# A change to a kernel

A Trainium2 kernel in raw Bass. Each change is traced through the code before it is run; then its result is given, and at the end why.

## The inputs

From the reference program:

~~~python
D_MODEL = 1024
BATCH = 1
SEQ = 512
DEPTH = 1
PLE_DIM = 256
HEAD_DIM = 64
A_Q_HEADS = 8
A_KV_HEADS = 2
A_GROUP = A_Q_HEADS // A_KV_HEADS
A_WINDOW = 128
B_HEADS = 8
B_PATTERNS = ((128, 1), (512, 4), (2048, 16))
N_HEADS_TOTAL = A_Q_HEADS + B_HEADS
A_Q = A_Q_HEADS * HEAD_DIM
A_KV = A_KV_HEADS * HEAD_DIM
B_W = B_HEADS * HEAD_DIM
D_IN = A_Q + 2 * A_KV + 3 * B_W
D_MIX = A_Q + B_W
D_FF = 2816
NUM_BUCKETS = 32
MAX_DISTANCE = 2048
BLOCK = 128
EPS = 1e-6
NEG_INF = -1e30
DEPTH_2 = 2
CTX_LEN = 256
GRID_W = 64
FOURIER_WIDTH = D_MODEL // 4
N_FOURIER_HEADS = 4
FOURIER_HEAD_DIM = FOURIER_WIDTH // N_FOURIER_HEADS
V_HEAD_DIM = 64
QK_NOPE_DIM = 64
QK_ROPE_DIM = 32
QK_HEAD_DIM = QK_NOPE_DIM + QK_ROPE_DIM
N_MLA_HEADS = (D_MODEL - FOURIER_WIDTH) // V_HEAD_DIM
MLA_WIDTH = N_MLA_HEADS * V_HEAD_DIM
Q_LORA_RANK = 384
KV_LORA_RANK = 128
MIX_WIDTH = FOURIER_WIDTH + MLA_WIDTH
IN_PROJ_WIDTH = FOURIER_WIDTH + Q_LORA_RANK + KV_LORA_RANK + QK_ROPE_DIM
def setup_inputs(seed=0):
    out = dict(first_inputs(seed))
    for name, value in second_inputs(seed + 1).items():
        if name != "x":
            out[name + "_2"] = value
    return out
def setup_inputs(seed=0):
    import zlib
    import numpy as np
    out = dict(_drawn_inputs(seed))
    spreads = {}
    factors = {'sinks': 8.0,
     'ffn2_pre_g': 2.878,
     'ffn2_post_g': 4.119,
     'ple_pre_g': 5.462,
     'ctx_2': 7.904,
     'c_ctx_2': 2.847,
     'b_ada_2': 3.662,
     'g_mix_2': 8.0,
     'b_fourier_2': 8.0,
     'g_q_a_2': 8.0,
     'w_q_b_2': 3.04,
     'g_kv_a_2': 8.0,
     'g_ffn_2': 8.0,
     'b_dw_2': 8.0,
     'g_final_2': 2.829}
    for name, (base, spread) in spreads.items():
        noise = np.random.default_rng([zlib.crc32(name.encode()), seed]).standard_normal(out[name].shape)
        drawn = base * np.exp(spread * noise) if base else spread * noise
        out[name] = __import__('jax').numpy.asarray(drawn.astype(out[name].dtype))
    for name, factor in factors.items():
        out[name] = (out[name] * factor).astype(out[name].dtype)
    return out
~~~

## The kernel

This version passes the check below. Parts that the changes do not touch are left out, as marked.

~~~python
from contextlib import ExitStack
import math
import numpy as np
import concourse.bass as bass
from concourse import mybir
F32 = mybir.dt.float32
F32R = mybir.dt.float32r
ALU = mybir.AluOpType
ACT = mybir.ActivationFunctionType
AX_X = mybir.AxisListType.X
P = 128
D = 1024
KD = D // P
TL, TC = 512, 256
# ... lines 15 to 25 left out
MLA_H, NOPE, ROPE = 12, 64, 32
MLA_SCALE = (NOPE + ROPE) ** -0.5
NMOD = 48
# ... lines 29 to 65 left out
class Cols:
    def __init__(self):
        self.at, self.n = {}, 0
    def add(self, name, tiles):
        self.at[name] = self.n
        self.n += tiles
# ... lines 72 to 80 left out
class Role:
    def __init__(self, sem, primed=0):
        self.sem, self.n, self.primed = sem, primed, primed
# ... lines 84 to 87 left out
class Span:
    def __init__(self, sem, base):
        self.sem, self.base = sem, base
    def on(self, k):
        v = self.base + k + 1
        return self.sem, max(v, 0) if isinstance(v, int) else v
# ... lines 94 to 103 left out
def build(nc, d):
    ctx = ExitStack()
    with ctx:
# ... lines 107 to 109 left out
        def sb(name, shape, dt=F32, at=None):
            size = int(np.prod(shape[1:])) * 4
            if at is None:
                at = place["next"]
                place["next"] += (size + 31) // 32 * 32
                assert place["next"] <= top, name
            return nc.alloc_sbuf_tensor_at(name, shape, dt, offset=at)
        KB = 1024
# ... lines 118 to 120 left out
        mod = sb("mod", [P, 2, NMOD, 2])
        gains = sb("gains", [P, 2, 2, 2, KD])
# ... lines 123 to 130 left out
        cx = sb("cx", [P, KD, TC])
# ... lines 132 to 136 left out
        XN = place["next"]
        xnh = sb("xnh", [P, KD, TL], F32R)
        xnl = sb("xnl", [P, KD, TL], F32R)
        HM = place["next"]
        hmh = sb("hmh", [P, KF, TL], F32R)
        hml = sb("hml", [P, KF, TL], F32R)
        SH = place["next"]
# ... lines 144 to 152 left out
        rstd = sb("rstd", [P, TL], at=SH)
        tmp = sb("tmp", [P, 2, TL], at=SH + 2 * KB)
        nt = dict(sq=sb("nt_sq", [P, 4, TL], at=HM + 60 * KB), rstd=rstd, tmp=tmp)
        nt_r2 = dict(nt, rstd=r2)
        fsb = sb("fsb", [P, 4, TL], at=XN)
        pn_ffn = dict(sq=sb("pf_sq", [P, 4, TL], at=XN + 8 * KB), rstd=rstd, tmp=tmp)
        pn_hm = dict(sq=sb("ph_sq", [P, 4, TL], at=HM + 48 * KB), rstd=rstd, tmp=tmp)
        f_hm = sb("f_hm", [P, KD, TL], at=HM + 72 * KB)
# ... lines 161 to 169 left out
        kh = sb("kh", [P, 10, TL], F32R, at=HM + 32 * KB)
        kl = sb("kl", [P, 10, TL], F32R, at=HM + 52 * KB)
        vh = sb("vh", [P, 4, 6 * 192], F32R, at=HM + 72 * KB)
        vl = sb("vl", [P, 4, 6 * 192], F32R, at=HM + 90 * KB)
        vt1 = sb("vt1", [P, TL], at=AR)
        sp = [sb(f"sp{i}", [P, 1280], at=at) for i, at in enumerate((AR, HM + 108 * KB))]
# ... lines 176 to 181 stand in the diff
        q2 = sb("q2", [96, MLA_H, TL], at=HM)
        k2 = sb("k2", [96, MLA_H, TL + TC], at=HM + 24 * KB)
        v2 = sb("v2", [P, 6, MLA_H * HD], at=HM + 60 * KB)
        qst2 = sb("qst2", [96, 2, TL], at=HM + 78 * KB)
        p2 = sb("p2", [P, 2, TL + TC], at=HM + 82 * KB)
        pt2 = sb("pt2", [P, 2, TL + TC], at=SH)
# ... lines 188 to 201 left out
        ps = ctx.enter_context(nc.psum_tensor("ps", [P, 8, TL], F32))
# ... lines 203 to 211 left out
        s_block2 = sem("block2_loads")
# ... lines 213 to 234 left out
        def col(name, n=0):
            return cols[:, bass.ds(COLS.at[name] + n, 1)]
# ... lines 237 to 255 left out
        def ring_act(e, base, n, evac=lambda j, i: None):
            def step(j, i):
                e.wait_ge(*used.on(base + BODY * i + j))
                evac(j, i)
                split_hi(e, base + j + HL, i)
            units(e, n, BODY, step)
        def ring_dve(e, base, n, evac=lambda j, i: None):
# ... lines 263 to 278 left out
        def dense(e, out, w, acts, T, kb=KD, wait_k=None):
# ... lines 280 to 295 left out
        class Setup:
            LOADS = 6
            def __init__(self):
                self.const = r["const"].span(4)
                self.negs = r["negs"].span(1)
                self.silu = r["silu_c"].span(1)
                self.first = None
                self.mm, self.relx = r["tab_mm"].span(1), r["relx"].span(1)
                self.tsb = r["tab_sb"].span(1)
# ... lines 305 to 346 left out
            def pe(self, e):
                e.wait_ge(*self.const.on(3))
# ... lines 349 to 357 left out
            def dve(self, e):
                self.wait(e)
                for s in range(RAW):
                    for n in range(4 * s, 4 * s + 4):
                        self.first.dve_scaled(e, n)
                    split_lo(e, s)
            def dve_rest(self, e):
                for s in range(RAW, HL):
                    split_lo(e, s)
                e.tensor_scalar(negs[:], negs[:], -1.0, None, ALU.mult).then_inc(self.negs.sem, 1)
        class Norm:
            def __init__(self, srcs, ready, T, dim, t, gain=None, shift=None, outs=None, plain=None, bank=4, order=None):
# ... lines 370 to 381 left out
            def act_squares(self, e, first=0, last=None):
                for n in range(first, self.n if last is None else last):
                    self.ready(e, n)
                    if n >= 4:
                        e.wait_ge(*self.ss.on(n - 4))
                    e.activation(self.t["sq"][:, n % 4, 0:self.T], self.srcs[n], ACT.Square).then_inc(self.sq.sem, 1)
            def pe_stats(self, e, first=0, last=None):
                for n in range(first, self.n if last is None else last):
                    e.wait_ge(*self.sq.on(n))
                    e.matmul(ps[:, self.bank, 0:self.T], ones[:], self.t["sq"][:, n % 4, 0:self.T], start=n == 0,
                             stop=n == self.n - 1, skip_group_check=True).then_inc(self.ss.sem, 1)
            def act_std(self, e, half=False):
                e.wait_ge(*self.ss.on(self.n - 1))
                f = 4.0 if half else 1.0
                e.activation(self.t["rstd"][:, 0:self.T], ps[:, self.bank, 0:self.T], ACT.Sqrt,
                             scale=f / self.dim, bias=eps[:, int(half):int(half) + 1]).then_inc(self.std.sem, 1)
            def dve_rstd(self, e):
                e.wait_ge(*self.std.on(0))
                e.reciprocal(self.t["rstd"][:, 0:self.T], self.t["rstd"][:, 0:self.T]).then_inc(self.rs.sem, 1)
            def act_scaled(self, e, first=0, last=None):
                for at in range(first, self.n if last is None else last):
                    n = self.order[at]
                    self.ready(e, n)
                    e.activation(self.outs[0][:, n, :], self.srcs[n], ACT.Copy, scale=self.gain(n)).then_inc(self.hi.sem, 1)
                    if at >= 4:
                        e.wait_ge(*self.ss.on(at - 4))
                    e.activation(self.t["sq"][:, at % 4, :], self.srcs[n], ACT.Square).then_inc(self.sq.sem, 1)
            def dve_scaled(self, e, at):
                n = self.order[at]
                e.wait_ge(*self.hi.on(at))
                e.scalar_tensor_tensor(out=self.outs[1][:, n, :], in0=self.srcs[n], scalar=self.gain(n),
                                       in1=self.outs[0][:, n, :].bitcast(F32), op0=ALU.mult,
                                       op1=ALU.subtract).then_inc(self.out.sem, 1)
            def act_hi(self, e):
                for n in range(self.n):
# ... lines 417 to 438 stand in the diff
                    e.scalar_tensor_tensor(out=self.plain[:, n, 0:self.T], in0=self.srcs[n], scalar=self.gain(n),
                                           in1=self.t["rstd"][:, 0:self.T], op0=ALU.mult,
                                           op1=ALU.mult).then_inc(self.out.sem, 1)
        class Modulation:
            def __init__(self, l):
                self.l, self.first = l, take("ada", NMOD)
                self.prod, self.prod_d = r["prod"].span(NMOD), r["prod_d"].span(NMOD)
                self.acc = r["mod_acc"].span(2 * NMOD)
                self.mod, self.gain = r["mod"].span(1), r["gain"].span(4)
            def pool(self, e):
                e.wait_ge(*setup.silu.on(0))
                def tile(j, i):
                    a = 2 * i + j
                    e.wait_ge(ada_full[j], 16 * (self.first // 2 + 1) + 16 * i)
                    e.wait_ge(*self.acc.on(2 * a - 2))
                    e.tensor_tensor(prod[:], ada[:, j, :], silu_c[:, 0, :], ALU.mult).then_inc(self.prod.sem, 1)
                units(e, NMOD, 2, tile)
            def dve(self, e, a, slot):
                e.wait_ge(*self.prod.on(a))
                e.tensor_tensor(ada[:, slot, :], ada[:, slot, :], silu_c[:, 1, :], ALU.mult).then_inc(self.prod_d.sem, 1)
            def act(self, e, a, slot):
                for v, (done, p_) in enumerate(((self.prod, prod[:]), (self.prod_d, ada[:, slot, :]))):
                    e.wait_ge(*done.on(a))
                    e.activation(p_, p_, ACT.Copy, accum_out=mod[:, self.l, bass.ds(a, 1), v]).then_inc(self.acc.sem, 1)
            def finish(self, e):
                e.wait_ge(*self.acc.on(2 * NMOD - 1))
                l, c = self.l, COLS.at[f"b_ada{self.l}"]
                e.tensor_tensor(mod[:, l], mod[:, l], cols[:, c:c + NMOD].unsqueeze(2).broadcast_to([P, NMOD, 2]),
                                ALU.add).then_inc(self.mod.sem, 1)
                e.wait_ge(*self.mod.on(0))
                for st in range(2):
                    for w, (g0, g) in enumerate(((8, "g_mix"), (32, "g_ffn"))):
                        c = COLS.at[f"{g}{l}"]
                        e.scalar_tensor_tensor(out=gains[:, l, st, w, :], in0=mod[:, l, g0:g0 + KD, st], scalar=1.0,
                                               in1=cols[:, c:c + KD], op0=ALU.add, op1=ALU.mult) \
                            .then_inc(self.gain.sem, 1)
        class Tiles:
            def __init__(self, units_):
                self.units = units_
            def on(self, n):
# ... lines 479 to 492 stand in the diff
                if host is not None:
                    self.host, host.guest = host, self.norm
            def act(self, e):
                if self is first_pre:
                    setup.act_rest(e)
                    self.norm.act_std(e)
                    return setup.act_conditioning(e)
                if self.late:
                    self.norm.act_scaled(e)
# ... lines 502 to 508 stand in the diff
            def pe(self, e):
                if self is first_pre:
                    setup.pe_rest(e)
                if self.late:
# ... lines 513 to 515 left out
                if not self.tiles:
                    e.wait_ge(*self.host.out.on(KD - 1))
            def dve(self, e):
                if self is first_pre:
                    setup.dve_rest(e)
                if self.stats:
                    self.norm.dve_rstd(e)
                if self.tiles and not self.late:
# ... lines 524 to 532 stand in the diff
                self.out = Tiles([(on_dve, order.index(n)) for n in range(KD)])
            def act(self, e):
                self.norm.act_squares(e, self.early)
                self.norm.act_std(e, self.half)
            def add(self, e, n):
                at = self.order.index(n)
                e.wait_ge(*self.upd.on(at))
                e.tensor_tensor(x[:, n, :], x[:, n, :], self.norm.t["tmp"][:, at % 2, :], ALU.add) \
                    .then_inc(self.out.units[n][0].sem, 1)
# ... lines 542 to 560 stand in the diff
        class GateUp:
            def __init__(self, T, pre, conv=None, mods=None):
                self.T, self.pre, self.xn, self.conv, self.mods = T, pre, pre.out, conv, mods
                if pre.late:
# ... lines 565 to 571 left out
            def pe(self, e):
# ... lines 573 to 584 left out
                if self.pre.late:
                    def first(j, i):
# ... lines 587 to 632 left out
            def dve(self, e):
                T = self.T
                def make_h(m, q, val):
                    e.wait_ge(*self.sil.on(m))
                    e.wait_ge(*self.h_lo.on(m - 2))
                    if self.conv is None:
                        e.tensor_tensor(hbuf[:, q, 0:T], sil[:, 0:T], val, ALU.mult).then_inc(self.h.sem, 1)
                    else:
                        e.scalar_tensor_tensor(out=hbuf[:, q, 0:T], in0=val, scalar=col(f"b_dw{self.conv}", m + KF),
                                               in1=sil[:, 0:T], op0=ALU.add, op1=ALU.mult).then_inc(self.h.sem, 1)
                def lo(m, q):
                    e.wait_ge(*self.h_hi.on(m))
                    dst = (slice(None), bass.ds(m, 1), slice(0, T))
                    e.tensor_tensor(hml[dst].rearrange("p a t -> p (a t)"), hbuf[:, q, 0:T],
                                    hmh[dst].rearrange("p a t -> p (a t)").bitcast(F32),
                                    ALU.subtract).then_inc(self.h_lo.sem, 1)
                def conv(j, m, q):
# ... lines 650 to 652 left out
                    for k, (o, s, w) in enumerate(((slice(1, T), slice(0, T - 1), f"w_dw0{l}"),
# ... lines 654 to 656 left out
                        e.scalar_tensor_tensor(out=y[:, q, o], in0=ps[:, j, s], scalar=col(w, m + off), in1=y[:, q, o],
                                               op0=ALU.mult, op1=ALU.add).then_inc(dn.sem, 1)
                def step(j, i):
# ... lines 660 to 663 left out
                    if j % 2 == 1:
                        if self.conv is None:
                            e.tensor_tensor(up[:], ps[:, j, :], r2[:], ALU.mult).then_inc(self.us.sem, 1)
# ... lines 667 to 676 left out
                    else:
                        if self.conv is None:
                            e.wait_ge(*self.sil.on(m - 1))
                            e.tensor_tensor(gate[:], ps[:, j, :], r2[:], ALU.mult).then_inc(self.gs.sem, 1)
# ... lines 681 to 686 left out
        class Down:
            guest = None
            SH = KF // 2
            def __init__(self, T, gu, stream=None, gate=None, x_role=None):
# ... lines 691 to 705 left out
            def bank(self, n):
# ... lines 707 to 751 left out
            def update(self, e, hf):
                xs, T = self.stream
# ... lines 754 to 773 left out
        class Ffn:
            def __init__(self, l, pre_gain, post_gain, ready, post, order=tuple(range(KD))):
# ... lines 776 to 783 left out
                srcs = [fsb[:, n, :] if n < 4 else ps[:, n - 4, :] for n in range(KD)]
                self.post = down.post = PostNorm(srcs, f_ready, pn_ffn, lambda n: col(post_gain, n), True, 4, order)
            def pe(self, e):
                self.pre.pe(e)
                self.gu.pe(e)
                self.down.pe(e)
                self.post.pe(e)
            def act(self, e):
                self.pre.act(e)
                self.gu.act(e)
                self.down.act(e)
                self.post.act(e)
            def dve(self, e):
                self.pre.dve(e)
                self.gu.dve(e)
                self.down.dve(e)
                self.post.dve(e)
            def pool(self, e):
                self.gu.pool(e)
        class Attention:
            def __init__(self, heads, tt, tiles, q, k, v, qst, p, pt, mix, dk, scale, ready, q0=0, kslot=None,
# ... lines 805 to 933 left out
            def act(self, e):
                n = self.heads * self.tt
                for u in range(n + 2):
                    if u >= 2:
                        self.copy_rest(e, u - 2)
                    if u < n:
                        self.exponents(e, u)
        class MixTurn:
            def __init__(self, mix, n, tt, outs, ready):
                self.mix, self.n, self.tt = mix, n, tt
                self.outs, self.ready = outs, ready
                self.mm, self.hi, self.out = r["mt_mm"].span(n), r["mt_hi"].span(n), r["mt"].span(n)
# ... lines 946 to 953 left out
            def act(self, e):
                T = self.tt * P
                for c in range(self.n):
                    e.wait_ge(*self.mm.on(c))
                    e.activation(self.outs[0][:, c, 0:T], ps[:, c % 4, 0:T], ACT.Copy).then_inc(self.hi.sem, 1)
            def dve(self, e):
                T = self.tt * P
                for c in range(self.n):
                    e.wait_ge(*self.hi.on(c))
                    e.tensor_tensor(self.outs[1][:, c, 0:T], ps[:, c % 4, 0:T],
                                    self.outs[0][:, c, 0:T].bitcast(F32), ALU.subtract).then_inc(self.out.sem, 1)
        class Mixer1:
            EARLY, N, H, STEPS = 5, len(IN1), 16, 18
            BANKS = ((7,), (5,), (2,), (7,), (5,), (2,), (5,), (7,), (2, 5), (2, 5), (7, 5), (7, 5), (7,), (5,), (7,), (7,),
# ... lines 968 to 971 left out
            def __init__(self, xn):
# ... lines 973 to 998 left out
            def order(self, h):
# ... lines 1000 to 1004 left out
            def keys(self, h, qt):
                first = max(qt - 1, 0) if h < 8 else 0
                return first, (qt + 1 - first) * P
            def s_ap(self, h, qt):
                _, n = self.keys(h, qt)
                bank, at = (qt // 2, 256 * (qt % 2)) if h < 8 else ((1, 384), (2, 0), (1, 0), (0, 0))[qt]
# ... lines 1011 to 1014 left out
            def st(self, what, h, qt):
# ... lines 1016 to 1047 left out
            def scores(self, e, h):
# ... lines 1049 to 1055 left out
                for u, qt, bank_done in self.order(h):
                    if h > 0:
                        e.wait_ge(*self.cmb.on(bank_done - 4))
                    first, n = self.keys(h, qt)
# ... lines 1060 to 1064 left out
            def turn(self, e, h):
# ... lines 1066 to 1073 left out
                for b, width in enumerate(self.PT_GROUPS[b_head]):
                    if h > 0 and b < len(self.PT_GROUPS[int(h - 1 >= 8)]):
                        e.wait_ge(*self.lo.on(self.group(h - 1, b)))
                    for kt in range(4):
                        if not lo_col <= at[kt] < lo_col + width:
                            continue
                        for qt in range(kt, 4 if b_head else min(kt + 2, 4)):
                            first, _ = self.keys(h, qt)
# ... lines 1082 to 1086 left out
            def values(self, e, h):
                b_head, side = int(h >= 8), h % 2
# ... lines 1089 to 1126 left out
            def act_in(self, e, s):
                kind, j = IN1[s]
                e.wait_ge(*used.on(self.base + s))
                bank = self.BANKS[s][0]
# ... lines 1131 to 1197 left out
            def dve_in(self, e, s):
                kind, j = IN1[s]
                e.wait_ge(*used.on(self.base + s))
                bank, hi0 = self.BANKS[s][0], self.hi0[s]
# ... lines 1202 to 1208 left out
                elif kind == "k":
                    for side in range(2):
                        a = slice(HD * side, HD * side + HD)
                        e.wait_ge(*self.in_hi.on(hi0 + 2 * side + 1))
                        for half in range(2):
                            e.scalar_tensor_tensor(out=kl[HD * half:HD * half + HD, 2 * j + side, :], in0=ps[a, bank, :],
                                                   scalar=col("b_in", 8 + j)[a], in1=kh[a, 2 * j + side, :].bitcast(F32),
                                                   op0=ALU.add, op1=ALU.subtract).then_inc(self.in_lo.sem, 1)
# ... lines 1217 to 1224 left out
            def combine(self, e, h):
# ... lines 1226 to 1228 left out
                for u, qt, bank_done in self.order(h):
                    first, n = self.keys(h, qt)
                    at, g0 = self.p_at(h, qt), (3 - qt + first) * P
                    e.wait_ge(*self.S.on(bank_done))
                    e.tensor_tensor_reduce(out=sp[h % 2][:, at:at + n], in0=self.s_ap(h, qt), in1=strip[h % 2][:, g0:g0 + n],
                                           scale=-0.125, scalar=negs[:, h:h + 1], op0=ALU.add, op1=ALU.min,
                                           accum_out=self.st(0, h, qt)).then_inc(self.cmb.sem, 1)
# ... lines 1236 to 1238 left out
            def turned_lo(self, e, h):
                lo_col = 0
                for b, width in enumerate(self.PT_GROUPS[int(h >= 8)]):
                    e.wait_ge(*self.hi.on(self.group(h, b)))
                    e.tensor_tensor(self.pt(h, 1, lo_col, width), ps[:, 3 + b, 0:width],
                                    self.pt(h, 0, lo_col, width).bitcast(F32), ALU.subtract) \
                        .then_inc(self.lo.sem, 1)
# ... lines 1246 to 1271 left out
            def pool(self, e):
# ... lines 1273 to 1281 left out
                for h in range(self.H):
                    e.wait_ge(*self.rinv.on(h))
                    for qt in range(4):
                        _, n = self.keys(h, qt)
                        p_ = sp[h % 2][:, self.p_at(h, qt):self.p_at(h, qt) + n]
                        e.tensor_scalar(p_, p_, stat[:, 2, h % 2, qt:qt + 1], None, ALU.mult).then_inc(self.scl.sem, 1)
                    if h + 2 < 8:
                        self.sink_columns(e, h + 2)
        class OutProj:
            guest = post = None
            def __init__(self, T, acts, ready, stream=None, gate=None, x_role=None):
                self.T, self.acts, self.ready, self.stream, self.gate = T, acts, ready, stream, gate
                self.base = take("slabs", KD)
                self.out = r["ev_a"].span(KD) if gate is None else r[x_role].span(KD)
# ... lines 1296 to 1327 left out
            def dve(self, e):
                if self.gate is None:
                    return ring_dve(e, self.base, KD)
                xs, T = self.stream
                def evac(j, i):
                    n = BODY * i + j
                    xa = xs[:, bass.ds(n, 1), 0:T].rearrange("p a t -> p (a t)")
                    e.scalar_tensor_tensor(out=xa, in0=ps[:, j, 0:T], scalar=self.gate(n), in1=xa, op0=ALU.mult,
                                           op1=ALU.add).then_inc(self.out.sem, 1)
                ring_dve(e, self.base, KD, evac)
                if self.guest is not None:
# ... lines 1339 to 1345 stand in the diff
                self.sg, self.y = r["sg"].span(KD), r["y"].span(KD)
                self.p_hi, self.p_lo = r["p_hi"].span(1), r["p_lo"].span(1)
            def pe(self, e):
                for n in range(KD):
# ... lines 1350 to 1352 left out
                    if n == 0:
                        dense_and_sums(e, ps[:, 0, :], slab(self.base), self.pre).then_inc(used.sem, 1)
# ... lines 1355 to 1360 stand in the diff
                    for n in range(4):
                        e.wait_ge(*self.gs.on(4 + n))
# ... lines 1363 to 1368 left out
            def act(self, e):
                e.wait_ge(*self.mods.gain.on(3))
                for dst, src in ((cx, d["ctxT"]), (rope, d["rope"])):
                    e.dma_start(dst[:], src).then_inc(s_block2, 16)
                e.dma_start(p_raw[:], d["pT"]).then_inc(s_pload, 16)
                for n in range(KD):
                    e.wait_ge(*self.gs.on(n))
                    e.activation(sg[:, n, :], sg[:, n, :], ACT.Sigmoid).then_inc(self.sg.sem, 1)
                    split_hi(e, self.base + n + HL)
# ... lines 1378 to 1383 stand in the diff
                for n in range(KD):
                    e.wait_ge(*used.on(self.base + n))
                    e.tensor_tensor(sg[:, n, :], ps[:, n % 4, :], r2[:], ALU.mult).then_inc(self.gs.sem, 1)
                    split_lo(e, self.base + n + HL)
# ... lines 1388 to 1394 stand in the diff
                        else:
# ... lines 1396 to 1405 stand in the diff
                self.first = 0 if full else 5
                self.fin_hi, self.fin = r["fin_hi"].span(self.tt if full else 0), r["fin"].span(self.tt if full else 0)
# ... lines 1408 to 1410 left out
            def cq_ready(self, e, c):
                e.wait_ge(*self.cq.on(c if self.full else 0))
            def pe(self, e):
                T, acts = self.T, (xnh, xnl)
                by_k = lambda kb: e.wait_ge(*self.xn.on(kb))
                for k in range(self.first, 7):
                    s = self.base + k - self.first
                    e.wait_ge(*lo_done.on(s))
                    w = slab(s)
                    if k < 2:
# ... lines 1421 to 1427 left out
                    else:
                        if self.full:
# ... lines 1430 to 1437 stand in the diff
                    if k == 1:
                        for t in range(self.tt):
                            e.activation(finh[:, t, :], ps[:, t, 0:256], ACT.Copy).then_inc(self.fin_hi.sem, 1)
# ... lines 1441 to 1446 stand in the diff
                    s = self.base + k - self.first
                    e.wait_ge(*used.on(s))
                    if k == 1:
                        for t in range(self.tt):
                            e.wait_ge(*self.fin_hi.on(t))
# ... lines 1452 to 1457 stand in the diff
                    rotary_add(e, out, 0, T, self.rot, 0, self.kr)
                else:
# ... lines 1460 to 1464 left out
        def rotary(e, out, bank, slot, T, rot):
            e.tensor_tensor(rt2[64:96, slot, 0:T], ps[96:128, bank, 0:T], rope[96:128, 0:T], ALU.mult).then_inc(rot.sem, 1)
            e.tensor_tensor(out, ps[64:96, bank, 0:T], rope[64:96, 0:T], ALU.mult).then_inc(rot.sem, 1)
        def rotary_add(e, out, slot, T, rot, n, done):
            e.wait_ge(*rot.on(n + 1))
            e.tensor_tensor(out, out, rt2[64:96, slot, 0:T], ALU.add).then_inc(done.sem, 1)
        class Fourier:
            def __init__(self, l, T, inp, nq, nkv):
# ... lines 1473 to 1478 left out
            def pe(self, e):
                T, tt = self.T, self.tt
                e.wait_ge(*self.inp.fin.on(tt - 1))
                e.wait_ge(*self.inp.kr.on(0))
# ... lines 1483 to 1554 left out
        class NormOnly:
            def __init__(self, norm):
                self.norm = norm
            def act(self, e):
                self.norm.act_squares(e)
                self.norm.act_std(e)
                self.norm.act_hi(e)
            def pe(self, e):
                self.norm.pe_stats(e)
            def dve(self, e):
                self.norm.dve_rstd(e)
                self.norm.dve_tiles(e)
        class QProj:
            def __init__(self, T, norm, rotate, four):
                self.T, self.norm, self.rotate, self.four = T, norm, rotate, four
                self.base = take("slabs", MLA_H // 2)
                self.a = r["ev_a"].span(MLA_H)
                self.v = r["q_add"].span(MLA_H if rotate else 0)
                self.rot = r["rot"].span(2 * MLA_H if rotate else 0)
# ... lines 1574 to 1610 left out
        class KVProj:
            guest = None
            def __init__(self, T, norm, key0, after=None):
                self.T, self.tt, self.norm, self.key0, self.after = T, T // P, norm, key0, after
                self.base = take("slabs", 2)
                n = MLA_H // 2 + self.tt
                self.vt = r["vt"].span(self.tt)
                self.a, self.v = r["ev_a"].span(n), r["ev_d"].span(n)
            def pe(self, e):
                T = self.T
                e.wait_ge(*self.norm.out.on(0))
                if self.after is not None:
                    e.wait_ge(*self.after.a.on(MLA_H - 1))
                    if self.after.rotate:
                        e.wait_ge(*self.after.rot.on(2 * MLA_H - 1))
# ... lines 1626 to 1638 left out
                for t in range(self.tt):
                    last = MLA_H // 2 + t - 2 if t >= 2 else (5 if t == 0 else 3)
                    e.wait_ge(*self.a.on(last))
                    e.wait_ge(*self.v.on(last))
# ... lines 1643 to 1686 left out
        class Final:
            def __init__(self, ready):
                self.norm = Norm([x[:, n, :] for n in range(KD)], ready, TL, D, nt, lambda n: col("g_final", n),
                                 plain=yout)
# ... lines 1691 to 1697 left out
            def pe(self, e):
                self.norm.pe_stats(e)
            def dve(self, e):
                self.norm.dve_rstd(e)
                self.norm.dve_plain(e)
# ... lines 1703 to 1709 stand in the diff
                self.norm = NormOnly(nk)
                self.kv = KVProj(TC, nk, TL)
            def pe(self, e):
                self.pre.pe(e)
                self.inp.pe(e)
                self.norm.pe(e)
                self.kv.pe(e)
            def act(self, e):
                self.pre.act(e)
                self.inp.act(e)
                self.norm.act(e)
                self.inp.act_spread(e)
                self.kv.act(e)
            def dve(self, e):
                self.pre.dve(e)
                self.inp.dve(e)
# ... lines 1726 to 1735 stand in the diff
                          lambda n: col(f"g_q{l}", n), zero, (cnh, cnl))
                nk = Norm([cq[:, 3, 0:T]], lambda e, n: inp.cq_ready(e, 3), T, P, nt2, lambda n: col(f"g_kv{l}", n),
                          zero, (cnh[:, 3:4, :], cnl[:, 3:4, :]), bank=7)
                four = self.four = Fourier(l, T, inp, nq, nk)
                qp = self.qp = QProj(T, nq, st == 0, four)
# ... lines 1741 to 1746 left out
                def ready(e):
# ... lines 1748 to 1758 left out
                    e.wait_ge(*turn.out.on(5))
                acts = [(xnh[:, k, 0:T], xnl[:, k, 0:T]) for k in range(2)] + \
# ... lines 1761 to 1767 stand in the diff
                self.kv.pe(e)
                self.att.pe(e)
# ... lines 1770 to 1776 stand in the diff
                self.kv.act(e)
                self.att.act(e)
# ... lines 1779 to 1785 stand in the diff
                self.kv.dve(e)
                self.att.dve(e)
# ... lines 1788 to 1791 left out
                self.att.pool(e)
        class LatentFfn:
# ... lines 1794 to 1800 stand in the diff
                self.pre.pe(e)
                self.gu.pe(e)
                self.down.pe(e)
            def act(self, e):
                self.pre.act(e)
                self.gu.act(e)
                self.down.act(e)
            def dve(self, e):
                self.pre.dve(e)
                self.gu.dve(e)
                self.down.dve(e)
# ... lines 1812 to 1814 left out
        after = lambda sp: (lambda e, n: e.wait_ge(*sp.on(n)))
        ffn1 = Ffn(0, "ffn1_pre_g", "ffn1_post_g", lambda e, n: e.wait_ge(x_full[n // 2], 16), None)
        first_pre = ffn1.pre
        setup.first = first_pre.norm
# ... lines 1819 to 1822 left out
        f_tiles = [f_hm[:, n, :] for n in range(KD)]
        post1 = outp.post = PostNorm(f_tiles, after(outp.out), pn_hm, lambda n: col("attn_post_g", n), False, KD, sums=KD - 1)
# ... lines 1825 to 1832 stand in the diff
        c_kv = Keys(1, after(c_ffn.down.out), host=x_ffn0.down)
        x_mix1 = Mixer(1, 0, after(x_ffn0.down.out), host=c_kv.kv)
        x_ffn1 = LatentFfn(1, 0, x_mix1.out.out)
        last = Final(after(x_ffn1.down.out))
# ... lines 1837 to 1866 left out
        def _(e):
# ... lines 1868 to 1871 left out
            outp.pe(e)
            post1.pe(e)
# ... lines 1874 to 1880 stand in the diff
            x_ffn0.pe(e)
            c_kv.pe(e)
            x_mix1.pe(e)
            x_ffn1.pe(e)
            last.pe(e)
        @block.scalar
        def _(e):
# ... lines 1888 to 1891 left out
            outp.act(e)
            post1.act(e)
# ... lines 1894 to 1900 stand in the diff
            x_ffn0.act(e)
            c_kv.act(e)
            x_mix1.act(e)
            x_ffn1.act(e)
            last.act(e)
        @block.vector
        def _(e):
# ... lines 1908 to 1911 left out
            outp.dve(e)
            post1.dve(e)
# ... lines 1914 to 1920 stand in the diff
            x_ffn0.dve(e)
            c_kv.dve(e)
            x_mix1.dve(e)
            x_ffn1.dve(e)
            last.dve(e)
# ... lines 1926 to 1946 left out
    T = (TL, TC)[st]
# ... lines 1948 to 2035 left out
~~~

## The check

Each version is built for the chip and then run in the instruction-level simulator with its race detector on. The run must end, and the outputs must be finite and agree with the reference within bounds. A version can fail by a data race, a semaphore race, a deadlock, NaN or inf, wrong values, a read of memory that it has not written, or a refusal by the build. The simulator fills memory that was never written with NaN and refuses most reads of bytes that still belong to an earlier tile.

## Change 1, to the kernel above

~~~diff
--- before.py
+++ after.py
@@ -176,6 +176,8 @@
         strip = [sb(f"strip{i}", [P, TL], at=at) for i, at in enumerate((AR + 5 * KB, HM + 113 * KB))]
         assert HM + 115 * KB <= top
         sg = sb("sg", [P, KD, TL], at=HM)
+        f_e = sb("f_e", [P, KD, TL], at=HM + 20 * KB)
+        nt_c = dict(sq=nt["sq"], rstd=sb("rstd_c", [P, TC], at=HM + 104 * KB), tmp=sb("tmp_c", [P, 2, TC], at=HM + 105 * KB))
         p_raw = sb("p_raw", [P, 2, TL], at=HM + 36 * KB)
         ph = sb("ph", [P, 2, TL], F32R, at=HM + 40 * KB)
         pl = sb("pl", [P, 2, TL], F32R, at=HM + 44 * KB)
@@ -417,22 +419,23 @@
                     e.wait_ge(*self.tmp.on(n))
                     e.activation(self.outs[0][:, n, 0:self.T], self.t["tmp"][:, n % 2, 0:self.T], ACT.Identity,
                                  bias=self.shift(n)).then_inc(self.hi.sem, 1)
-            def dve_tiles(self, e):
+            def dve_tiles(self, e, first=0, last=None):
+                last = self.n if last is None else last
                 e.wait_ge(*self.rs.on(0))
                 def lo(n):
                     e.wait_ge(*self.hi.on(n))
                     e.scalar_tensor_tensor(out=self.outs[1][:, n, 0:self.T], in0=self.t["tmp"][:, n % 2, 0:self.T],
                                            scalar=self.shift(n), in1=self.outs[0][:, n, 0:self.T].bitcast(F32),
                                            op0=ALU.add, op1=ALU.subtract).then_inc(self.out.sem, 1)
-                for n in range(self.n):
+                for n in range(first, last):
                     if n >= 2:
                         e.wait_ge(*self.out.on(n - 2))
                     e.scalar_tensor_tensor(out=self.t["tmp"][:, n % 2, 0:self.T], in0=self.srcs[n],
                                            scalar=self.gain(n), in1=self.t["rstd"][:, 0:self.T],
                                            op0=ALU.mult, op1=ALU.mult).then_inc(self.tmp.sem, 1)
-                    if n >= 1:
+                    if n > first:
                         lo(n - 1)
-                lo(self.n - 1)
+                lo(last - 1)
             def dve_plain(self, e):
                 e.wait_ge(*self.rs.on(0))
                 for n in range(self.n):
@@ -479,14 +482,14 @@
                 sp, k = self.units[n]
                 return sp.on(k)
         class PreNorm:
-            def __init__(self, stream, ready, gain, shift, post=None, std_free=lambda e: None, host=None, whole=False,
-                         late=False):
+            def __init__(self, stream, ready, gain, shift, post=None, host=None, whole=False, late=False,
+                         t=None, bank=4):
                 xs, T = stream
                 self.late = late
                 self.norm = Norm([xs[:, n, 0:T] for n in range(KD)], ready, T, D,
-                                 nt_r2 if late else pn_ffn if whole else nt, gain, shift, (xnh, xnl),
-                                 order=post.order if late and post else None)
-                self.out, self.std_free = self.norm.out, std_free
+                                 t or (nt_r2 if late else pn_ffn if whole else nt), gain, shift, (xnh, xnl),
+                                 bank=bank, order=post.order if late and post else None)
+                self.out = self.norm.out
                 self.stats, self.tiles = host is None, not whole
                 if late and post is not None:
                     post.next = self.norm
@@ -502,7 +505,6 @@
                     return self.norm.act_std(e)
                 if self.stats:
                     self.norm.act_squares(e)
-                    self.std_free(e)
                     self.norm.act_std(e)
                 if self.tiles:
                     self.norm.act_hi(e)
@@ -524,9 +526,9 @@
                     self.norm.dve_tiles(e)
         class PostNorm:
             def __init__(self, srcs, ready, t, gain, half, early=0, order=tuple(range(KD)),
-                         sums=0):
+                         sums=0, bank=4):
                 self.sums = sums
-                self.norm = Norm(srcs, ready, TL, D, t, gain)
+                self.norm = Norm(srcs, ready, TL, D, t, gain, bank=bank)
                 self.half, self.early, self.gain, self.order, self.next = half, early, gain, order, None
                 self.upd = r["upd"].span(KD)
                 on_dve = r["x"].span(KD)
@@ -542,19 +544,21 @@
             def pe(self, e):
                 self.norm.pe_stats(e, self.sums)
             def dve(self, e):
+                self.norm.dve_rstd(e)
+                self.updates(e)
+            def updates(self, e, first=0, last=KD):
                 m = self.norm
-                m.dve_rstd(e)
                 e.wait_ge(*m.rs.on(0))
-                for at, n in enumerate(self.order):
+                for at, n in list(enumerate(self.order))[first:last]:
                     if at >= 2:
                         e.wait_ge(*self.out.on(self.order[at - 2]))
                     e.scalar_tensor_tensor(out=m.t["tmp"][:, at % 2, :], in0=m.srcs[n], scalar=self.gain(n),
                                            in1=m.t["rstd"][:], op0=ALU.mult, op1=ALU.mult).then_inc(self.upd.sem, 1)
-                    if at >= 1:
+                    if at > first:
                         self.add(e, self.order[at - 1])
                     if at >= 2 and self.next is not None:
                         self.next.dve_scaled(e, at - 2)
-                self.add(e, self.order[KD - 1])
+                self.add(e, self.order[last - 1])
                 if self.next is not None:
                     self.next.dve_scaled(e, KD - 2)
                     self.next.dve_scaled(e, KD - 1)
@@ -1339,7 +1343,7 @@
                     self.guest.dve_rstd(e)
         class Embed:
             def __init__(self, pre, mods):
-                self.pre, self.mods = pre, mods
+                self.pre, self.mods, self.guest = pre, mods, None
                 self.gs = r["gs"].span(KD)
                 self.base = take("slabs", 10)
                 self.e = r["e"].span(6)
@@ -1355,6 +1359,10 @@
                         self.pre.norm.pe_stats(e, KD - 1)
                     else:
                         dense(e, ps[:, n % 4, :], slab(self.base + n), (xnh, xnl), TL).then_inc(used.sem, 1)
+                    if n == 3:
+                        self.guest.pe_stats(e, 0, 4)
+                    if n == 5:
+                        self.guest.pe_stats(e, 4)
                 e.wait_ge(*self.p_lo.on(0))
                 for s in range(2):
                     e.wait_ge(*lo_done.on(self.base + KD + s))
@@ -1378,6 +1386,13 @@
                     if n == 3:
                         e.wait_ge(s_pload, 16)
                         e.activation(ph[:], p_raw[:], ACT.Copy).then_inc(self.p_hi.sem, 1)
+                    if n == 2:
+                        self.guest.act_squares(e, 0, 4)
+                    if n == 4:
+                        self.guest.act_squares(e, 4)
+                    if n == 6:
+                        self.guest.act_std(e)
+                self.guest.act_hi(e)
                 ring_act(e, self.base + KD, 2)
             def dve(self, e):
                 e.wait_ge(*self.pre.norm.rs.on(0))
@@ -1388,7 +1403,10 @@
                     if n == 3:
                         e.wait_ge(*self.p_hi.on(0))
                         e.tensor_tensor(pl[:], p_raw[:], ph[:].bitcast(F32), ALU.subtract).then_inc(self.p_lo.sem, 1)
+                    if n == 6:
+                        self.guest.dve_rstd(e)
                 for s in range(2):
+                    self.guest.dve_tiles(e, 4 * s, 4 * s + 4)
                     for n in range(4):
                         if n < 3:
                             e.wait_ge(*self.e.on(3 * s + n))
@@ -1396,10 +1414,11 @@
                             e.wait_ge(*used.on(self.base + KD + s))
                         if s == 0:
                             e.wait_ge(*self.sg.on(4 * s + n))
-                        e.tensor_tensor(f_hm[:, 4 * s + n, :], sg[:, 4 * s + n, :], ps[:, n, :], ALU.mult) \
+                        e.tensor_tensor(f_e[:, 4 * s + n, :], sg[:, 4 * s + n, :], ps[:, n, :], ALU.mult) \
                             .then_inc(self.y.sem, 1)
                     split_lo(e, self.base + KD + s + HL)
         class LatentIn:
+            side = None
             def __init__(self, T, xn, key0, rotate, full):
                 self.T, self.tt, self.xn, self.key0, self.rotate, self.full = T, T // P, xn, key0, rotate, full
                 self.base = take("slabs", 7 if full else 2)
@@ -1430,8 +1449,13 @@
                             e.wait_ge(*self.fin.on(0))
                         mm = dense(e, ps[:, 0, 0:T], w, acts, T)
                     mm.then_inc(used.sem, 1)
+                    if self.side is not None and k < 2:
+                        e.wait_ge(*emb.y.on(KD - 1))
+                        self.side.norm.pe_stats(e, 4 * k, 4 * k + 4)
             def act(self, e):
                 T = self.T
+                if self.side is not None:
+                    self.side.norm.act_squares(e, 0, 4)
                 for k in range(self.first, 7):
                     s = self.base + k - self.first
                     e.wait_ge(*used.on(s))
@@ -1441,6 +1465,10 @@
                     if 2 <= k < 6:
                         e.activation(cq[:, k - 2, 0:T], ps[:, (5, 6, 7, 4)[k - 2], 0:T], ACT.Copy).then_inc(self.cq.sem, 1)
                     split_hi(e, s + HL)
+                    if self.side is not None and k == 0:
+                        self.side.norm.act_squares(e, 4)
+                    if self.side is not None and k == 1:
+                        self.side.norm.act_std(e)
             def dve(self, e):
                 T = self.T
                 for k in range(self.first, 7):
@@ -1452,6 +1480,10 @@
                             e.tensor_tensor(finl[:, t, :], ps[:, t, 0:256], finh[:, t, :].bitcast(F32),
                                             ALU.subtract).then_inc(self.fin.sem, 1)
                     split_lo(e, s + HL)
+                    if self.side is not None and k == 1:
+                        self.side.norm.dve_rstd(e)
+                    if self.side is not None and 2 <= k < 6:
+                        self.side.updates(e, 2 * k - 4, 2 * k - 2)
                 out = k2[64:96, 0, self.key0:self.key0 + T]
                 if self.rotate:
                     rotary(e, out, 0, 0, T, self.rot)
@@ -1703,7 +1735,7 @@
         class Keys:
             def __init__(self, l, x_ready, host):
                 self.pre = PreNorm((cx, TC), x_ready, lambda n: gains[:, l, 1, 0, n:n + 1], lambda n: mod[:, l, n, 1:2],
-                                   None, lambda e: None, host, True)
+                                   None, host, True)
                 inp = self.inp = LatentIn(TC, self.pre.out, TL, False, False)
                 nk = Norm([cq[:, 3, 0:TC]], lambda e, n: inp.cq_ready(e, 3), TC, P, nt2, lambda n: col(f"g_kv{l}", n),
                           lambda n: col("zero", n), (cnh[:, 3:4, :], cnl[:, 3:4, :]), bank=7)
@@ -1726,10 +1758,11 @@
                 self.norm.dve(e)
                 self.kv.dve(e)
         class Mixer:
-            def __init__(self, l, st, x_ready, std_free=lambda e: None, host=None):
+            def __init__(self, l, st, x_ready, host=None, pre=None):
                 T, xs, key0 = ((TL, x, 0), (TC, cx, TL))[st]
-                self.pre = PreNorm((xs, T), x_ready, lambda n: gains[:, l, st, 0, n:n + 1],
-                                   lambda n: mod[:, l, n, st:st + 1], None, std_free, host)
+                self.own_pre = pre is None
+                self.pre = pre or PreNorm((xs, T), x_ready, lambda n: gains[:, l, st, 0, n:n + 1],
+                                          lambda n: mod[:, l, n, st:st + 1], None, host)
                 inp = self.inp = LatentIn(T, self.pre.out, key0, st == 0, True)
                 zero = lambda n: col("zero", n)
                 nq = Norm([cq[:, c, 0:T] for c in range(3)], lambda e, n: inp.cq_ready(e, n), T, 3 * P, nt,
@@ -1761,7 +1794,8 @@
                     [(m2h[:, k, 0:T], m2l[:, k, 0:T]) for k in range(6)]
                 self.out = OutProj(T, acts, mixed, (xs, T), lambda n: mod[:, l, bass.ds(16 + n, 1), st], ("x", "cx")[st])
             def pe(self, e):
-                self.pre.pe(e)
+                if self.own_pre:
+                    self.pre.pe(e)
                 self.inp.pe(e)
                 self.four.pe(e)
                 self.qp.pe(e)
@@ -1770,7 +1804,8 @@
                 self.turn.pe(e)
                 self.out.pe(e)
             def act(self, e):
-                self.pre.act(e)
+                if self.own_pre:
+                    self.pre.act(e)
                 self.inp.act(e)
                 self.four.act(e)
                 self.qp.act(e)
@@ -1779,7 +1814,8 @@
                 self.turn.act(e)
                 self.out.act(e)
             def dve(self, e):
-                self.pre.dve(e)
+                if self.own_pre:
+                    self.pre.dve(e)
                 self.inp.dve(e)
                 self.four.dve(e)
                 self.qp.dve(e)
@@ -1794,7 +1830,7 @@
             def __init__(self, l, st, x_done, host=None, whole=False):
                 T, xs = ((TL, x), (TC, cx))[st]
                 self.pre = PreNorm((xs, T), lambda e, n: e.wait_ge(*x_done.on(n)), lambda n: gains[:, l, st, 1, n:n + 1],
-                                   lambda n: mod[:, l, 24 + n, st:st + 1], None, lambda e: None, host, whole)
+                                   lambda n: mod[:, l, 24 + n, st:st + 1], None, host, whole)
                 self.gu = GateUp(T, self.pre, conv=l)
                 self.down = Down(T, self.gu, (xs, T), lambda n: mod[:, l, 40 + n, st:st + 1], ("x", "cx")[st])
             def pe(self, e):
@@ -1825,8 +1861,13 @@
         ffn2 = Ffn(1, "ffn2_pre_g", "ffn2_post_g", after(post1.out), post1, (4, 5, 6, 7, 0, 1, 2, 3))
         pre2 = PreNorm((x, TL), after(ffn2.post.out), lambda n: col("ple_pre_g", n), lambda n: col("zero", n), ffn2.post, late=True)
         emb = Embed(pre2, ffn2.gu.mods)
-        post2 = PostNorm(f_tiles, after(emb.y), pn_hm, lambda n: col("ple_post_g", n), False)
-        c_mix = Mixer(0, 1, lambda e, n: e.wait_ge(s_block2, 32), lambda e: e.wait_ge(*post2.out.on(KD - 1)))
+        c_pre = PreNorm((cx, TC), lambda e, n: e.wait_ge(s_block2, 32), lambda n: gains[:, 0, 1, 0, n:n + 1],
+                        lambda n: mod[:, 0, n, 1:2], t=nt_c, bank=5)
+        emb.guest = c_pre.norm
+        post2 = PostNorm([f_e[:, n, :] for n in range(KD)], after(emb.y), pn_hm, lambda n: col("ple_post_g", n), False,
+                         bank=3)
+        c_mix = Mixer(0, 1, None, pre=c_pre)
+        c_mix.inp.side = post2
         x_mix0 = Mixer(0, 0, after(post2.out), host=c_mix.out)
         c_ffn = LatentFfn(0, 1, c_mix.out.out, host=x_mix0.out)
         x_ffn0 = LatentFfn(0, 0, x_mix0.out.out, host=c_ffn.down, whole=True)
@@ -1874,7 +1915,6 @@
             ffn2.pe(e)
             pre2.pe(e)
             emb.pe(e)
-            post2.pe(e)
             c_mix.pe(e)
             x_mix0.pe(e)
             c_ffn.pe(e)
@@ -1894,7 +1934,6 @@
             ffn2.act(e)
             pre2.act(e)
             emb.act(e)
-            post2.act(e)
             c_mix.act(e)
             x_mix0.act(e)
             c_ffn.act(e)
@@ -1914,7 +1953,6 @@
             ffn2.dve(e)
             pre2.dve(e)
             emb.dve(e)
-            post2.dve(e)
             c_mix.dve(e)
             x_mix0.dve(e)
             c_ffn.dve(e)
~~~

### Trace

1. The hunks, in order.
 - New buffers: `f_e` [P,8,512] at HM+20 KB; `nt_c` with `rstd_c` at HM+104 KB and `tmp_c` at HM+105 KB; its `sq` is `nt["sq"]`.
 - `dve_tiles` takes first/last.
 - `PreNorm` loses `std_free` and gains `t` and `bank`. `PostNorm` gains `bank`, and its `dve` is split into `dve_rstd` and `updates(first, last)`.
 - `Embed` gets a `guest` norm: PE stats after n=3 and n=5, ACT squares after n=2 and n=4, std at n=6, `act_hi` before `ring_act`, DVE rstd at n=6, and `dve_tiles` four tiles per s. Products now go to `f_e`.
 - `LatentIn` gets `side`: squares, stats, std, rstd and updates among slabs k.
 - `Mixer` changes its signature, and `Keys` and `LatentFfn` only drop `lambda e: None` from their `PreNorm` calls. `Mixer` may skip its own pre.
 - The wiring puts `c_pre` on bank 5 and `post2` on bank 3, and the three `post2` queue calls are removed.

2. Addresses. `sg` is 8*512*4 = 16 KB, HM to HM+16. `f_e` is HM+20 to HM+36 and ends exactly where `p_raw` starts. `ph` and `pl` end at HM+48, and `ph_sq` is HM+48 to HM+56. `nt_sq` is HM+60 to HM+68. `rstd_c` takes 1 KB and `tmp_c` 2 KB, so they end at HM+107, below the asserted HM+115. The placements of `r2`, `cq` and `finh` are left out, so overlap with those cannot be settled.

3. Does the guest's square reuse `nt_sq` while `pre2` still needs it? `pre2` is late and uses `nt_r2`, the same sq. ACT at n=2 has passed `e.wait_ge(*self.gs.on(n))`. DVE makes gs only after `e.wait_ge(*self.pre.norm.rs.on(0))`, which follows std and the last ss. Those reads are finished, so this closes.

4. Guest statistics in `Embed`. ACT writes squares 0 to 3 after gs(2), and PE reads them after slab 3. ACT squares 4 to 7 come after gs(4) and wait ss(0) to ss(3), given by PE before slab 4. PE reads them after slab 5. ACT std at n=6 waits ss(7), already issued by PE without needing anything later. DVE at n=6 increments gs(6), then splits, then waits std(0); ACT reaches std after gs(6). No cycle arises here. `ready` waits `s_block2` at 32, from the two DMAs that ACT itself issued earlier.

5. `dve_tiles` by halves. In the first half, n=0 writes tmp; n=1 writes tmp then runs lo(0); n=2 waits out(0); n=3 waits out(1); and the half closes with lo(3). In the second half, n=4 waits out(2) and skips lo because 4 > 4 is false; it ends with lo(7). Each lo runs once and the slot waits hold, so the function itself is sound.

6. The end of `Embed` on both queues. After n=7, ACT issues `self.guest.act_hi(e)`, which is the undivided loop `for n in range(self.n)` with `e.wait_ge(*self.tmp.on(n))`, and only then `ring_act(e, self.base + KD, 2)`. DVE runs, for s=0: tiles 0 to 3, four products into `f_e`, `split_lo(e, self.base + KD + s + HL)`; then for s=1: tiles 4 to 7. With b for the base, the highest slab split by ACT before `act_hi` is b+7+HL, from `split_hi(e, self.base + n + HL)` at n=7.

7. Can ACT leave `act_hi`? Tiles 0 to 3 proceed: DVE makes tmp(0) to tmp(3) and waits hi(0) to hi(3), which ACT gives. ACT then stands at tmp(4). The only issuer of tmp(4) is the DVE call with s=1, `dve_tiles(e, 4, 8)`.

8. Can DVE reach s=1? The first-half products wait sg(0) to sg(3), which ACT gives in its earlier loop, and e(0) to e(2) and used(b+8). PE needs gs(4) to gs(7), p_lo and lo_done(b+8) for these. The gs and p_lo signals come from the earlier DVE loop, and lo_done(b+8) also does when HL is at least 1. Those products therefore do not need the stuck part of ACT. DVE then comes to `split_lo` of slab b+8+HL.

9. Does that split need ACT? The bodies of `split_hi` and `split_lo` are left out. The pairing is printed: ACT makes a slab's high part and DVE its low part, as in `ph` then `pl`, where the subtract waits `p_hi`, and in `h_hi` before the low part of h. A low part is the raw value minus the rounded high part, so slab b+8+HL needs its high part first. The call that makes it is `ring_act` at j=0, `split_hi(e, base + j + HL, i)` with base b+8, which stands behind `act_hi` on ACT. The Trainium skill, on queues in its PSUM page, gives ScalarE and VectorE strict FIFO queues, so neither call can pass the other.

10. This makes a ring. ACT waits tmp(4); tmp(4) stands behind DVE's low split of slab b+8+HL; that split waits the high split of the same slab; that high split stands behind ACT's wait. In the old code no guest work stood between the ACT loop and `ring_act`, so used(b+8) was enough to release the split. PE cannot break the ring, since it issues neither signal.

11. Remaining places, `updates`. The range 0..2 issues upd 0, upd 1, add 0, add 1. The range 2..4 waits out of 0 and 1, and ends with adds 2 and 3. `post2.next` is None, so the trailing `dve_scaled` calls do not run. The other users call the full range and get the old order.

12. Side statistics. PE waits y(7) before bank 3 is overwritten, and y(7) is the last read of that bank in `Embed`. At k=1, `finl` reads `ps[:, t, 0:256]` with t = 0 and 1, so bank 3 is free. `post2` reads `rstd` at SH in k=2 to k=5. The later nq norm writes it after PE's wait on kr(0), which DVE issues after all updates. `k2[64:96, 0, 512:768]` at HM+26 KB overlaps `f_e` tile 3, but its DVE write follows upd 7, which the last add awaited. These close.

13. Semaphore order. `c_pre` is built before `post2` and runs before it in sq, ss, std and rs; `c_mix` and its inner norms follow both. Span bases match issue order, so no wait is aimed at the wrong count.

14. Weighing. The ring in step 10 does not depend on timing: every schedule reaches ACT at tmp(4) and DVE at the split of slab b+8+HL. It comes before any `LatentIn` side work. The one unprinted link is the wait inside `split_lo`, which the arithmetic of the split demands. The forecast is that the run stops in `Embed` with ACT and DVE waiting on each other.

Verdict before the run: it deadlocks (chance of passing: 8 in 100).

### Result

The version deadlocked.

~~~text
DeadlockException: Deadlock detected!
simulate(): machine quiescent with 10 timeline(s) still parked — deadlock:
  Core 0: DVE waits for ACT, ACT waits for DVE.
  The program has branches, so an instruction said to be still to come may never run.
  Core 0: DVE is stuck at I-15198 (TensorTensor, kernel.py:254): slab_hi (Sem117) is 170 and must be >= 171. ACT I-11899 (Activation, kernel.py:249) would add 1, but comes 5 instructions after I-11889, where ACT is stuck; 136 more instructions would add to it.
  Core 0: ACT is stuck at I-11889 (Activation, kernel.py:420): tmp (Sem146) is 12 and must be >= 13. DVE I-15201 (TensorScalarPtr, kernel.py:433) would add 1, but comes 2 instructions after I-15198, where DVE is stuck; 64 more instructions would add to it.
  Core 0: PE is stuck at I-3976 (EventSemaphore, just before kernel.py:393): y (Sem198) is 4 and must be >= 8. DVE I-15217 (TensorTensor, kernel.py:1417) would add 1, but comes 10 instructions after I-15198, where DVE is stuck; 3 more instructions would add to it.
  Core 0: SP is stuck at I-18501 (FusedRegOps, just before kernel.py:242): slab_lo (Sem118) is 170 and must be >= 171. DVE I-15198 (TensorTensor, kern
~~~

## Trying a fix

Step 10's ring: DVE's split lacks `slab_hi` 171, ACT's undivided `act_hi` lacks `tmp` 13. ACT must alternate halves with slabs. PE, parked on `y` 8 before `pe_stats`, shows another slip: slab 0 likely overwrites bank 0 first, so that wait must precede the loop.

~~~diff
--- before.py
+++ after.py
@@ -415,6 +415,6 @@
                                        in1=self.outs[0][:, n, :].bitcast(F32), op0=ALU.mult,
                                        op1=ALU.subtract).then_inc(self.out.sem, 1)
-            def act_hi(self, e):
-                for n in range(self.n):
+            def act_hi(self, e, first=0, last=None):
+                for n in range(first, self.n if last is None else last):
                     e.wait_ge(*self.tmp.on(n))
                     e.activation(self.outs[0][:, n, 0:self.T], self.t["tmp"][:, n % 2, 0:self.T], ACT.Identity,
@@ -1393,6 +1393,8 @@
                     if n == 6:
                         self.guest.act_std(e)
-                self.guest.act_hi(e)
-                ring_act(e, self.base + KD, 2)
+                for s in range(2):
+                    self.guest.act_hi(e, 4 * s, 4 * s + 4)
+                    e.wait_ge(*used.on(self.base + KD + s))
+                    split_hi(e, self.base + KD + s + HL)
             def dve(self, e):
                 e.wait_ge(*self.pre.norm.rs.on(0))
@@ -1433,4 +1435,6 @@
                 T, acts = self.T, (xnh, xnl)
                 by_k = lambda kb: e.wait_ge(*self.xn.on(kb))
+                if self.side is not None:
+                    e.wait_ge(*emb.y.on(KD - 1))
                 for k in range(self.first, 7):
                     s = self.base + k - self.first
@@ -1451,5 +1455,4 @@
                     mm.then_inc(used.sem, 1)
                     if self.side is not None and k < 2:
-                        e.wait_ge(*emb.y.on(KD - 1))
                         self.side.norm.pe_stats(e, 4 * k, 4 * k + 4)
             def act(self, e):
~~~

ACT now gives `hi` 0 to 3, waits `used` of slab b+8 and splits it before `tmp(4)`, the order DVE follows; counts stay the same. PE waits `y(7)` before slab 0, and DVE needs nothing later from PE to give it. The remaining risk is an overlap of `f_e`, which `updates` reads until k=5, with the left-out places of `finh`, `finl` or `cq`, which the deadlock would have hidden. A pass is more likely than not. Chance of passing: 68 in 100.

The patched version passed the check.

The run confirms that the ring is gone; the version was not run on a chip. No run tested the `y` move alone. Waiting for `y(7)` before slab 0 orders more than banks 0 and 1 need, which is `y(5)`. So "must precede the loop" is false: an added `y(5)` wait there would come after the last reads of both banks, and the `y(7)` wait for bank 3 could stay where it was. The overwrite was a guess at left-out lines. "splits it" is false: ACT splits b+8+HL. "ACT must alternate halves with slabs" is false too: if DVE made all eight tiles before its first product, the undivided `act_hi` would get every `tmp` before DVE reaches the split.

## Why change 1 failed

The deciding rule comes from code and message: two engines stop for good when each one's next instruction waits for an increment queued behind the other's blocked instruction. In the old code no guest work stood between the ACT loop and `ring_act`'s splits. A chip would hang too, since these are real semaphore waits that no engine can skip.

A second rule bears on the moved wait: in the quadrants that its last reader on another engine uses, a bank may be written only after that reader. Before the change, `post2.pe` stood between `Embed` and `LatentIn` on PE, and its statistics waited for the products.

The trace in hindsight. The forecast was right; steps 6 to 10 decided it. The message settles step 9's doubt over the left-out body of `split_lo`.

Step 12 is incomplete. Nothing printed contradicts its points on bank 3, `rstd` and `k2`, but it left out banks 0 and 1. In the failing version `e.wait_ge(*emb.y.on(KD - 1))` follows the slab k=0 matmuls. Fin results lie in banks 0 and 1, and products 4 and 5 read those banks. PE was parked at that wait with `y` at 4, so it had likely overwritten them already; the slab 0 matmuls themselves are left out. No run showed that race: the deadlock came first, and the patched version moves the wait before the loop.

Step 2 left overlaps open on left-out placements; the patched version's pass showed no fault from one.

To carry over. When one engine's loop is split with other work between the halves, check that no signal which that work needs from the partner engine stands behind the partner's wait for the second half. When work moves across a stage boundary, also check every PSUM bank the next stage writes first, not just the newly assigned one.
